# A change to a kernel

A Trainium2 kernel in raw Bass. Each change is traced through the code before it is run; then its result is given, and at the end why.

## The inputs

From the reference program:

~~~python
D_MODEL = 1024
BATCH = 1
SEQ = 256
DEPTH = 2
HEAD_DIM = 64
HEADS_PER_GROUP = 8
DILATION_GROUPS = ((128, 1), (512, 4), (2048, 16))
N_GROUPS = len(DILATION_GROUPS)
N_ATTN_HEADS = N_GROUPS * HEADS_PER_GROUP
QKV_WIDTH = N_ATTN_HEADS * HEAD_DIM
ATTN_OUT = HEADS_PER_GROUP * HEAD_DIM
CONV_WIDTH = D_MODEL
CONV_K = 3
D_FF = ((8 * D_MODEL // 3) + 127) // 128 * 128
IN_WIDTH = 3 * QKV_WIDTH + 3 * CONV_WIDTH + 2 * D_MODEL
NUM_BUCKETS = 32
MAX_DISTANCE = 2048
BLOCK = 128
N_SUB = 3
EPS = 1e-6
NEG_INF = -1e30
DEPTH_2 = 1
CHUNK = 64
N_HEADS = 16
N_KV_HEADS = 4
WINDOW = 128
WINDOW_CHUNKS = WINDOW // CHUNK
N_BUCKETS = 32
MAX_DISTANCE_2 = 128
LRU_WIDTH = D_MODEL
LRU_BLOCKS = 16
LRU_BLOCK = LRU_WIDTH // LRU_BLOCKS
CONV_WIDTH_2 = 4
LRU_C = 8.0
D_FF_2 = 2816
RMS_EPS = 1e-6
Q_W = N_HEADS * HEAD_DIM
KV_W = N_KV_HEADS * HEAD_DIM
IN_W = Q_W + 2 * KV_W + 2 * LRU_WIDTH
N_BRANCHES = 2
NEG_INF_2 = -1e30
_drawn_inputs = setup_inputs
def setup_inputs(seed=0):
    out = dict(first_inputs(seed))
    for name, value in second_inputs(seed + 1).items():
        if name != "x":
            out[name + "_2"] = value
    return out
def setup_inputs(seed=0):
    import zlib
    import numpy as np
    out = dict(_drawn_inputs(seed))
    spreads = {}
    factors = {'rg_a_b_2': 4.374, 'attn_sinks_2': 8.0, 'ffn2_post_g_2': 3.552}
    for name, (base, spread) in spreads.items():
        noise = np.random.default_rng([zlib.crc32(name.encode()), seed]).standard_normal(out[name].shape)
        drawn = base * np.exp(spread * noise) if base else spread * noise
        out[name] = __import__('jax').numpy.asarray(drawn.astype(out[name].dtype))
    for name, factor in factors.items():
        out[name] = (out[name] * factor).astype(out[name].dtype)
    return out
~~~

## The kernel

This version passes the check below. Parts that the changes do not touch are left out, as marked.

~~~python
import itertools
import math
from contextlib import ExitStack
import concourse.bass as bass
from concourse import mybir
F32 = mybir.dt.float32
F32R = mybir.dt.float32r
ALU = mybir.AluOpType
ACT = mybir.ActivationFunctionType
AX = mybir.AxisListType.X
P = 128
T = 256
D = 1024
KC = D // P
FF = 2816
UC = 256
NG = FF // UC
DEPTH = 2
HD = 64
# ... lines 20 to 30 left out
TAIL_AT1, TAIL_AT2 = 30, 14
# ... lines 32 to 57 left out
def slot_tables():
    slot, prev, full, last, free = [], [], [], {}, {}
# ... lines 60 to 81 left out
def ffn_ada(s):
# ... lines 83 to 86 left out
    units = [(p0, u) for u in range(u0, 12 if p1 > p0 else u1)] + [(p1, u) for u in range(u1 if p1 > p0 else 0)]
    units = iter(units)
# ... lines 89 to 101 left out
def stat_events():
    ev = [("n", 0, t) for t in range(2)]
    for s in range(NORMS):
        first = "f" if s == 5 else "p"
# ... lines 106 to 128 left out
def build(nc, a, out):
    ctx = ExitStack()
    with ctx:
        def sb(name, shape, dt=F32, where=None):
            return (where or ctx).enter_context(nc.sbuf_tensor(name, shape, dt))
        def sem(name):
            return ctx.enter_context(nc.semaphore(name))
        scr1 = nc.dram_tensor("bias_lines_1", (24, 384), F32, kind="Internal").ap()
        scr2 = nc.dram_tensor("bias_lines_2", (16, 384), F32, kind="Internal").ap()
        raw = sb("raw", [P, 4, 2048])
        with ExitStack() as r:
            early = sb("early", [P, 6, 2048], F32, r)
# ... lines 141 to 158 stand in the diff
        cs = sb("cs", [P, KC])
        cwl = sb("cwl", [P, 24])
# ... lines 161 to 176 left out
        with ExitStack() as r:
            w3 = sb("w3", [P, 2, 2048], F32R, r)
            ones_w = sb("ones_w", [P, P], F32R, r)
# ... lines 180 to 191 left out
        with ExitStack() as r:
            q1 = sb("q1", [P, 12, T], F32, r)
            k1 = sb("k1", [P, 12, T], F32, r)
            v1 = sb("v1", [P, 2, QKV], F32, r)
        with ExitStack() as r:
            mH1 = sb("mH1", [P, KC, T], F32R, r)
            mL1 = sb("mL1", [P, KC, T], F32R, r)
# ... lines 199 to 206 stand in the diff
                k2s = sb("k2s", [P, 2, T], F32, rr)
                v2 = sb("v2", [P, 2, T], F32, rr)
            with ExitStack() as rr:
                mH2 = sb("mH2", [P, KC, T], F32R, rr)
                mL2 = sb("mL2", [P, KC, T], F32R, rr)
                ya2 = sb("ya2", [P, 512], F32, rr)
                m322 = sb("m322", [P, 512], F32, rr)
        with ExitStack() as r:
            xn_a = sb("xn_a", [P, D], F32, r)
            ub_a = sb("ub_a", [P, KC, P], F32, r)
            ada_b = sb("ada_second", [P, 2 * D], F32, r)
            final_b = sb("final_b", [P, D], F32, r)
            sb("pad_b", [P, D], F32, r)
            xn_b = sb("xn_b", [P, D], F32, r)
            ub_b = sb("ub_b", [P, KC, P], F32, r)
        ada_b = ada_b[:, :].rearrange("p (k f) -> p k f", k=KC)
        xc, gl, ra, ig, lt, lw = (acc[:, i * 512:(i + 1) * 512] for i in range(6))
# ... lines 224 to 241 left out
        hs = f3[:, :].rearrange("p (t f) -> p t f", t=2)
        sg = f1[:, :].rearrange("p (t f) -> p t f", t=2)
        PA = ctx.enter_context(nc.psum_tensor("PA", [P, 1024], F32))
        PB = ctx.enter_context(nc.psum_tensor("PB", [P, 1024], F32))
        PC = ctx.enter_context(nc.psum_tensor("PC", [P, 2048], F32))
        prod = [PA[:, 0:512], PA[:, 512:1024], PC[:, 1536:2048]]
        both = [PA[:, :], PC[:, 0:1024], PC[:, 1024:2048]]
        MOD = PB[:, 512:528]
        SC = PC[:, 0:1024]
        PT = PB[:, 0:768]
        OB = PC[:, 1024:1280]
        OT = PC[:, 1280:1536]
        RA = PB[:, 512:1024]
        RX = PC[:, 1536:2048]
# ... lines 256 to 267 stand in the diff
        ada_full2 = sem("ada_full2")
        ada_in = [sem(f"ada_in{i}") for i in range(4)]
        ada_d, ada_p, ada_used = sem("ada_d"), sem("ada_p"), sem("ada_used")
        first_low = sem("first_low")
        hi_done, lo_done, unit_done = sem("hi_done"), sem("lo_done"), sem("unit_done")
# ... lines 273 to 281 left out
        gate_h, gate_l = sem("gate_h"), sem("gate_l")
# ... lines 283 to 288 left out
        cv_act, c32_done, cH_done = sem("cv_act"), sem("c32_done"), sem("cH_done")
# ... lines 290 to 318 left out
        TAIL1 = [("ga", 0), ("ga", 1), ("ya", 0), ("gc", 0), ("yc", 0), ("gc", 1), ("yc", 1),
                 ("ga", 2), ("ga", 3), ("ya", 1), ("gc", 2), ("yc", 2), ("gc", 3), ("yc", 3)]
        TAIL2 = [(k, j) for j in range(4) for k in ("ga", "gc", "ya", "yc")]
        TAIL2 = TAIL2[:2] + TAIL2[4:5] + TAIL2[2:4] + TAIL2[5:]
# ... lines 323 to 331 left out
        BANK1, BANK2 = tail_banks(TAIL1, True), tail_banks(TAIL2, False)
# ... lines 333 to 343 left out
        def d_ready(eng, s, t, h):
            if (t, h) == (1, 1):
                eng.wait_ge(unit_done, BASE[s] + UNITS[STAGES[s]])
# ... lines 347 to 350 left out
        def _(sp):
# ... lines 352 to 401 left out
            def tail(s, at, units, srcs, wo, ada):
                for n, (kind, j) in enumerate(units):
                    view, c0, w = srcs[kind]
                    load(BASE[s] + at + n, view[:, :, c0 + j * w:c0 + (j + 1) * w])
                    if ada and n - 4 in TAIL_ADA[:-1]:
                        load_ada((ada, 6 + TAIL_ADA.index(n - 4)))
                for j in range(4):
                    load(BASE[s] + at + len(units) + j, wo[:, 2 * j:2 * j + 2, :])
# ... lines 410 to 429 left out
            for u in range(8):
                sp.dma_start(first_ada(u), ada_v[0][:, :, u * UC:(u + 1) * UC])                    .then_inc(raw_full[u] if u < 4 else ada_in[u - 4], 16)
# ... lines 432 to 451 left out
        def _(gp):
# ... lines 453 to 463 left out
            def load_gate(s):
# ... lines 465 to 471 left out
                gp.dma_start(gate_b[:, :], src.to_broadcast([P, D])).then_inc(gb_full, 16)
# ... lines 473 to 477 left out
            gp.dma_start(sinks[:, :], a["attn_sinks_2"].to_broadcast([P, 16])).then_inc(sink_full, 16)
# ... lines 479 to 519 left out
        def _(act):
            A = nc.scalar.activation
            def split(n):
                act.wait_ge(raw_full[n % 3], RAW_FULL[n])
                if PREV[n] >= 0:
                    act.wait_ge(unit_done, finished(PREV[n]))
                A(parts_of(n)[0], raw[:, n % 3, :], ACT.Copy).then_inc(hi_done, 1)
            def after(n):
                act.wait_ge(unit_done, finished(n))
            def ones_wide():
# ... lines 530 to 536 stand in the diff
                ready(0)
                A(f2[:, :], source(0), ACT.Square, accum_out=rowsq[:, E, 0:1]).then_inc(sq_done, 1)
                act.wait_ge(sq_done, next(sums))
                A(rowsq[:, E, 2:3], rowsq[:, E, 0:1], ACT.Identity, scale=k / D,
                  bias=eps[:, (0 if k == 1.0 else 1):(1 if k == 1.0 else 2)]).then_inc(sq_done, 1)
                next(sums)
            def row_second(e, source, ready, k):
# ... lines 544 to 547 left out
                A(rowsq[:, E, 3:4], rowsq[:, E, 1:2], ACT.Sqrt, scale=k / D, bias=rowsq[:, E, 2:3])\
# ... lines 549 to 640 left out
            def ffn(s, fo):
                b = BASE[s]
                def silu(i, t):
# ... lines 644 to 653 left out
                    else:
                        A(sg[:, t, :], pair(i)[:, t * 512:t * 512 + UC], ACT.Silu).then_inc(sil_done, 1)
                def hidden(i):
# ... lines 657 to 659 left out
                    A(by_tile(hid(cH, i)), turned(i), ACT.Copy).then_inc(hH_done, 2)
                def hidden_tile(i, t):
                    act.wait_ge(hT_done, (fo * NG + i) * 2 + t + 1)
                    A(by_tile(hid(cH, i))[:, t], turned(i)[:, t], ACT.Copy).then_inc(hH_done, 1)
# ... lines 664 to 688 left out
            def tick(blk, st0, s0, k, n=4):
                if 1 <= k <= n:
# ... lines 691 to 695 left out
                    A(pT[:, 0:np_ * w], PT[:, 0:np_ * w], ACT.Copy).then_inc(pt_done, 1)
# ... lines 697 to 708 left out
            def chunk_T(n, c, oH):
                act.wait_ge(ot_done, n + 1)
                A(oH[:, c, :], OT, ACT.Copy).then_inc(oh_done, 1)
            def tail(s, at, units, banks, to_gate, gbias, mH, m32, n0, per_chunk):
                b = BASE[s] + at
                for n, (kind, j) in enumerate(units):
                    last = n == len(units) - 1
                    if n == 0:
                        per_chunk()
                    if last:
                        split(b + n + 3)
                    after(b + n)
                    if kind == "yc" and not last:
                        split(b + n + 3)
                    if kind in ("ga", "gc"):
                        dst = to_gate(kind, j)
                        if gbias is None:
                            A(dst[:, :], banks[n], ACT.Sigmoid).then_inc(sg_done, 1)
                        else:
                            for m in range(2):
                                c = gbias + (KC if kind == "ga" else 0) + 2 * j + m
                                i = A(dst[:, m * T:(m + 1) * T], banks[n][:, m * T:(m + 1) * T],
                                      ACT.Sigmoid, bias=vec[:, c:c + 1])
                            i.then_inc(sg_done, 1)
                    elif kind == "yc":
                        act.wait_ge(m32_done, n0 + j + 1)
                        A(mH[:, 2 * j:2 * j + 2, :].rearrange("p c t -> p (c t)"), m32[:, :], ACT.Copy)\
                            .then_inc(mH_done, 1)
                    if last:
                        split(b + n + 4)
                    elif kind != "yc":
                        split(b + n + 3)
                A(spare[:, :], eps[:, 0:1], ACT.Sqrt)
# ... lines 742 to 787 left out
            def mixer(s, l):
                b = BASE[s]
                for n in range(6):
                    after(b + n)
                    if n % 2:
                        for t in range(2):
                            i = A(v1[:, t, n // 2 * 512:(n // 2 + 1) * 512], pair(1 - n // 2 % 2)[:, t * 512:(t + 1) * 512],
                                  ACT.Copy)
                        i.then_inc(v_done, 1)
                    split(b + n + 3)
                for n in range(12):
                    after(b + 6 + n)
                    A((k1 if n % 2 else q1)[:, n // 2 * 2:n // 2 * 2 + 2, :],
                      both[n % 3].rearrange("p (c e t) -> p c e t", c=2, e=2)[:, :, 1, :], ACT.Copy).then_inc(qa_done, 1)
                    split(b + 9 + n)
                    if n == 2:
                        gate_high(s)
# ... lines 805 to 811 stand in the diff
                    conv_high(3)
                for j in range(4):
                    c = b + 18 + 3 * j
                    if j:
                        chunk_T(l * 4 + j - 1, j - 1, oH1)
# ... lines 817 to 821 left out
                    A(f1[:, :], prod[0], ACT.Copy).then_inc(cv_act, 1)
# ... lines 823 to 825 left out
                    A(f2[:, :], prod[1], ACT.Copy).then_inc(cv_act, 1)
# ... lines 827 to 860 left out
            A(k2[:, :, :].rearrange("p c t -> p (c t)"), prod[1], ACT.Copy).then_inc(kq_done, 1)
# ... lines 862 to 873 left out
            def recurrent_gates(j):
# ... lines 875 to 877 left out
                for m in range(2):
                    c = 2 * j + m
                    A(ra[:, m * T:(m + 1) * T], RA[:, m * T:(m + 1) * T], ACT.Sigmoid,
                      bias=vec[:, V_BA + c:V_BA + c + 1])
                    g = A(ig[:, m * T:(m + 1) * T], RX[:, m * T:(m + 1) * T], ACT.Sigmoid,
                          bias=vec[:, V_BX + c:V_BX + c + 1])
                g.then_inc(lru_a, 1)
            def lru(j, stage):
                if stage == 0:
                    act.wait_ge(lru_v, 6 * j + 1)
                    A(lt, lw, ACT.Tanh, scale=-1.0)
                    A(ra, lw, ACT.Exp).then_inc(lru_a, 1)
                elif stage == 1:
                    act.wait_ge(lru_v, 6 * j + 3)
# ... lines 892 to 898 stand in the diff
            for hu in range(2 * len(SPREAD)):
                t, c, u = tick_of(hu), chunk_of(hu), hu // 2 - 1
                j, i = divmod(hu - 2, 6)
                if i == 4 and 0 <= j < 4:
# ... lines 903 to 905 left out
                    A(gl, prod[(1, 0, 1, 0)[j]], ACT.Copy).then_inc(gc_done, 1)
                if t is not None:
                    tick(2, 32, 0, t, STEPS)
                if c is not None:
                    chunk_T(8 + c, c, oH2)
# ... lines 911 to 938 left out
        def _(dve):
            V = nc.vector
            def split(n):
                dve.wait_ge(hi_done, n + 1)
                h, l = parts_of(n)
                V.tensor_tensor(l, raw[:, n % 3, :], h.bitcast(F32), ALU.subtract).then_inc(lo_done, 1)
            def low_part(n, half):
                h, l = parts_of(n)
                c = slice(half * 1024, (half + 1) * 1024)
                dve.wait_ge(hi_done, n + 1)
                i = V.tensor_tensor(l[:, c], raw[:, n % 3, c], h[:, c].bitcast(F32), ALU.subtract)
                if half:
                    i.then_inc(lo_done, 1)
                else:
                    i.then_inc(first_low, 1)
            def after(n):
# ... lines 955 to 961 stand in the diff
                for k in range(1, KC):
                    dve.drain()
                    i = V.scalar_tensor_tensor(o, w[:, k, :], cs[:, k:k + 1], o, ALU.mult, ALU.add)
                i.then_inc(done, 1)
            def ada(unit):
                if unit is None:
                    return
                n = ada_no(*unit)
                if n in TWICE:
                    dve.wait_ge(ada_full2, (TWICE.index(n) + 1) * 16)
                    ada_unit(unit[1] * UC, ada_b, ada_used)
                else:
                    dve.wait_ge(raw_full[3], ada_full(n) * 16)
                    ada_unit(unit[1] * UC, raw[:, 3, :].rearrange("p (k f) -> p k f", k=KC), ada_used)
# ... lines 976 to 1030 left out
            def add_gated(s, t, halves=(0, 1)):
                for h in halves:
                    xh = x[:, t, h * 512:(h + 1) * 512]
# ... lines 1034 to 1040 left out
            def final_norm(t):
# ... lines 1042 to 1044 left out
                for h in range(2):
                    xh = x[:, t, h * 512:(h + 1) * 512]
# ... lines 1047 to 1055 left out
            def post_added(s, t, between=None):
                rs = recip(("p", s, t))
                for h, f in enumerate((f1, f3)):
                    xh = x[:, t, h * 512:(h + 1) * 512]
                    V.scalar_tensor_tensor(xh, f[:, :], rs, xh, ALU.mult, ALU.add).then_inc(x_done, 1)
# ... lines 1061 to 1127 left out
            def ffn(s, fo, first=None):
# ... lines 1129 to 1143 left out
                def low_tile(i, t):
                    dve.wait_ge(hH_done, (fo * NG + i) * 2 + t + 1)
                    V.tensor_tensor(by_tile(hid(cL, i))[:, t], turned(i)[:, t], by_tile(hid(cH, i))[:, t].bitcast(F32),
                                    ALU.subtract).then_inc(hL_done, 1)
# ... lines 1148 to 1233 left out
            def tail(s, at, units, banks, to_gate, mH, mL, m32, ya, wide, n0, sg0, per_chunk, ada_):
                sgn = sg0
                b = BASE[s] + at
                for n, (kind, j) in enumerate(units):
                    if ada_ is not None and n in TAIL_ADA:
                        ada((ada_, 5 + TAIL_ADA.index(n)))
                    if n == 0:
                        per_chunk()
                    after(b + n)
                    if kind in ("ga", "gc"):
                        sgn = sgn + 1
                    elif kind == "ya":
                        dve.wait_ge(sg_done, sgn)
                        if wide:
                            for e in range(2):
                                V.tensor_tensor(ya[:, e * 512:(e + 1) * 512], banks[n][:, e * 512:(e + 1) * 512],
                                                to_gate("ga", e)[:, :], ALU.mult)
                        else:
                            V.tensor_tensor(ya[:, :], banks[n], to_gate("ga", j)[:, :], ALU.mult)
                    else:
                        dve.wait_ge(sg_done, sgn)
                        V.tensor_tensor(m32[:, :], banks[n], to_gate("gc", j)[:, :], ALU.mult)
                        dve.drain()
                        e = (j % 2) if wide else 0
                        V.tensor_tensor(m32[:, :], m32[:, :], ya[:, e * 512:(e + 1) * 512], ALU.add)\
                            .then_inc(m32_done, 1)
                        split(b + n + 3)
                        dve.wait_ge(mH_done, n0 + j + 1)
                        V.tensor_tensor(mL[:, 2 * j:2 * j + 2, :].rearrange("p c t -> p (c t)"), m32[:, :],
                                        mH[:, 2 * j:2 * j + 2, :].rearrange("p c t -> p (c t)").bitcast(F32),
                                        ALU.subtract).then_inc(mL_done, 1)
                        dve.wait_ge(mL_done, n0 + j + 1)
                    if kind != "yc":
                        split(b + n + 3)
                split(b + len(units) + 3)
# ... lines 1269 to 1310 left out
            def mixer(s, l):
# ... lines 1312 to 1327 left out
                def conv(j, taps):
                    for tap in taps:
                        if tap == 0:
                            for m in range(2):
                                V.tensor_scalar(f3[:, m * T:(m + 1) * T], cpad[:, m, 2:2 + T],
# ... lines 1333 to 1335 left out
                        for m in range(2):
                            V.scalar_tensor_tensor(f3[:, m * T:(m + 1) * T], cpad[:, m, 2 + tap:2 + tap + T],
                                                   cwl[:, tap * 8 + 2 * j + m:tap * 8 + 2 * j + m + 1],
                                                   f3[:, m * T:(m + 1) * T], ALU.mult, ALU.add)
                    if taps[-1] == 2:
                        dve.drain()
# ... lines 1342 to 1349 stand in the diff
                    conv(3, (0, 1, 2))
                    conv_low(3)
                for j in range(4):
                    c = b + 18 + 3 * j
                    if j:
                        chunk_T(l * 4 + j - 1, j - 1, oH1, oL1)
# ... lines 1356 to 1413 left out
            def lru(j, stage):
# ... lines 1415 to 1421 left out
                elif stage == 1:
                    dve.wait_ge(lru_a, 3 * j + 2)
                    V.tensor_tensor(lw, ra, ra, ALU.mult)
                    dve.drain()
                    V.scalar_tensor_tensor(lw, lw, 1.0, lt, ALU.add, ALU.mult).then_inc(lru_v, 1)
                elif stage == 2:
# ... lines 1428 to 1430 left out
                    for m in range(2):
                        V.tensor_tensor_scan(lw[:, m * T:(m + 1) * T], ra[:, m * T:(m + 1) * T],
                                             lt[:, m * T:(m + 1) * T], 0.0, ALU.mult, ALU.add)
                    dve.drain()
                    dve.wait_ge(gl_done, j + 1)
# ... lines 1436 to 1443 stand in the diff
                V.tensor_copy(cpad[:, :, 4:], prod[1 - j % 2].rearrange("p (c t) -> p c t", c=2)).then_inc(cp_done, 1)
                if c is not None:
                    chunk_T(8 + c, c, oH2, oL2)
                dve.drain()
                for m in range(2):
                    c = 2 * j + m
                    V.tensor_scalar(xc[:, m * T:(m + 1) * T], cpad[:, m, 1:1 + T],
# ... lines 1451 to 1453 left out
            def taps2(j, taps):
                for tap in taps:
                    dve.drain()
                    for m in range(2):
                        c = V_CONV2 + 8 * tap + 2 * j + m
                        i = V.scalar_tensor_tensor(xc[:, m * T:(m + 1) * T], cpad[:, m, 1 + tap:1 + tap + T],
# ... lines 1460 to 1462 left out
            for hu in range(2 * len(SPREAD)):
# ... lines 1464 to 1480 left out
                if i == 0 and j == 4 and c is not None:
                    chunk_T(8 + c, c, oH2, oL2)
                if hu % 2 == 1 and u >= 0:
                    split(b + 6 + u)
                if i == 3 and c is not None:
                    chunk_T(8 + c, c, oH2, oL2)
# ... lines 1487 to 1489 left out
            tail(7, TAIL_AT2 + 3, TAIL2[3:], BANK2[3:], gate_home2, mH2, mL2, m322, ya2, False, 8, 19, last_chunks,
# ... lines 1491 to 1493 left out
        @block.tensor
        def _(pe):
# ... lines 1496 to 1506 stand in the diff
                MM(o, xh, wl[:, c0:c0 + w], start=False, stop=False, skip_group_check=True)
                return MM(o, xh, wh[:, c0:c0 + w], start=False, stop=last, skip_group_check=True)
            def need(Aq, t, k):
# ... lines 1510 to 1524 stand in the diff
                wh, wl = parts_of(n)
# ... lines 1526 to 1532 stand in the diff
                i.then_inc(unit_done, 1)
            def wide(n, o, kh, t, first, last, Aq=None, mid=None):
# ... lines 1535 to 1539 left out
                for e in range(2):
                    if halves and e:
                        arrive(n)
                    for kk in (0, 1) if e == 0 else (2, 3):
                        k = 4 * kh + kk
                        if Aq is not None:
                            need(Aq, t, k)
                        i = tok3(o, n, kk * 512, 512, tile_of(nh, k, t), tile_of(nl, k, t),
                                 first and kk == 0, last and kk == 3)
# ... lines 1549 to 1551 left out
            def mods(p, part):
                pe.wait_ge(ada_used, ada_no(p, 7) + 1)
                for c in range(4 * part, 4 * part + 4):
                    i = MM(MOD[:, c:c + 1], acc[:, c * P:(c + 1) * P], ones[:, 0:1], start=True, stop=True)
                if part == 3:
                    i.then_inc(mod_done, 1)
            def gate_sums(p):
# ... lines 1559 to 1567 stand in the diff
                src = x[:, t, :] if bare else norm_tiles(Aq)[0]
                for h in range(2):
                    if bare:
# ... lines 1571 to 1573 left out
                    for c in range(4 * h, 4 * h + 4):
                        i = nc.tensor.transpose(PC[:, t * D + c * P:t * D + (c + 1) * P], src[:, c * P:(c + 1) * P],
                                                ident[:, :])
                    i.then_inc(tn_done, 1)
            def ffn(s, fo, first=None):
                b = BASE[s]
                def up(i, kh, t, Aq=None, mid=None):
                    n = b + up_unit(i, kh)
                    m = wide(n, pair(i)[:, t * 512:(t + 1) * 512], kh, t, kh == 0, kh == 1, Aq, mid)
                    if t:
                        m.then_inc(unit_done, 1)
# ... lines 1585 to 1591 left out
                def down(i, t, h):
# ... lines 1593 to 1598 left out
                    if (t, h) == (1, 1):
                        m.then_inc(unit_done, 1)
# ... lines 1601 to 1643 left out
            def tick(blk, st0, s0, k, v, taken=None, n=4):
                if k < n:
# ... lines 1646 to 1649 left out
                    for g, (qt, qc, p0, kt, kc, _) in enumerate(parts(blk, s)):
                        c0 = g * w if blk == 1 else g * 512 + 256 - w
# ... lines 1652 to 1654 left out
                if 1 <= k <= n:
# ... lines 1656 to 1660 left out
                    for b in range(len(parts(blk, s)) * nb):
                        c0 = b * P if blk == 1 else b // nb * (width(s) + 1) + b % nb * P
                        i = nc.tensor.transpose(PT[:, b * P:(b + 1) * P], S[:, s % 2, c0:c0 + P], ident[:, :])
                    i.then_inc(t_done, 1)
                if 2 <= k:
# ... lines 1666 to 1669 left out
                    if taken is not None:
                        pe.wait_ge(ol_done, taken)
                    nb = width(s) // P
                    ps = parts(blk, s)
                    for g in range(len(ps)):
                        for kb in range(nb):
                            lone = blk == 2
                            c0 = (s % 2) * P + (g * HD if lone else 0)
                            i = MM(OB[:, c0:c0 + HD], pT[:, (g * nb + kb) * P:(g * nb + kb + 1) * P],
                                   v[:, kb, ps[g][5]:ps[g][5] + HD],
                                   start=(kb == 0 and (lone or g == 0)),
                                   stop=(kb == nb - 1 and (lone or g == len(ps) - 1)), skip_group_check=True)
                    i.then_inc(av_done, 1)
            def chunk_T(n, ring, o_need):
                pe.wait_ge(o_done, o_need)
                if n is not None:
                    pe.wait_ge(ol_done, n)
# ... lines 1687 to 1706 stand in the diff
                    arrive(b + j)
                    pe.wait_ge(mL_done, n0 + j + 1)
                    for h in range(2):
                        for kk in range(2):
                            m = tok3(PC[:, t * D + h * 512:t * D + (h + 1) * 512], b + j, kk * D + h * 512, 512,
                                     tile_of(mH, 2 * j + kk, t), tile_of(mL, 2 * j + kk, t),
                                     j == 0 and kk == 0, j == 3 and kk == 1)
                        if j == 3 and (t, h) != (1, 1):
                            m.then_inc(d_done, 1)
                    if t:
                        m.then_inc(unit_done, 1)
# ... lines 1718 to 1731 left out
            MM(PA[:, 512:512 + KC], crow[:, :], ident[0:KC, 0:KC], start=True, stop=True).then_inc(c_turned, 1)
# ... lines 1733 to 1760 left out
            def bias_lines():
# ... lines 1762 to 1765 left out
                MM(PC[0:16, 1536:1920], relt2[:, :], oneh2[:, :], start=True, stop=True).then_inc(lines_mm, 1)
            def mixer(s, l):
                b = BASE[s]
                def value(n, t, Aq=None, mid=None):
                    m = wide(b + n, pair(1 - n // 2 % 2)[:, t * 512:(t + 1) * 512], n % 2, t, n % 2 == 0, n % 2 == 1,
                             Aq, mid)
                    if t:
                        m.then_inc(unit_done, 1)
# ... lines 1774 to 1790 left out
                pe.wait_ge(gate_rdy, s + 1)
                for j in range(4):
# ... lines 1793 to 1810 stand in the diff
                mixer(3 * l + 1, l)
                ffn(3 * l + 2, 2 * l + 1)
            ffn(6, 4)
            b = BASE[7]
            def values2(t, Aq):
                arrive(b)
                for k in range(KC):
                    need(Aq, t, k)
                    m = tok3(prod[0][:, t * UC:(t + 1) * UC], b, k * UC, UC, tile_of(nh, k, t), tile_of(nl, k, t),
                             k == 0, k == KC - 1)
                return m
# ... lines 1822 to 1829 stand in the diff
                elif u == 13:
                    pe.wait_ge(lru_a, 3 * 3 + 1)
# ... lines 1832 to 1839 left out
            for hu in range(2 * len(SPREAD)):
                u, m = divmod(hu, 2)
                t, c, k, o = tick_of(hu), chunk_of(hu), b + 3 + u, prod[(u + 1) % 2 if u < 13 else 2]
                if m == 0:
                    arrive(k)
                    if u != 1:
                        bank_free(u)
# ... lines 1847 to 1854 stand in the diff
                    if t == 0:
                        pe.wait_ge(ks_done, 1)
# ... lines 1857 to 1859 left out
                for j in range(4):
                    if hu == CONV_AT[j] + 2:
# ... lines 1862 to 1864 left out
                        for e in range(2):
                            MM(RA[:, e * T:(e + 1) * T], wrg[:, 0, 2 * j + e, :], xc[:, e * T:(e + 1) * T],
                               start=True, stop=True, skip_group_check=True)
                            g = MM(RX[:, e * T:(e + 1) * T], wrg[:, 1, 2 * j + e, :], xc[:, e * T:(e + 1) * T],
                                   start=True, stop=True, skip_group_check=True)
# ... lines 1870 to 1886 stand in the diff
    def bucket1(dist):
        d = np.maximum(dist, 1).astype(np.float32)
# ... lines 1889 to 1919 left out
~~~

## The check

Each version is built for the chip and then run in the instruction-level simulator with its race detector on. The run must end, and the outputs must be finite and agree with the reference within bounds. A version can fail by a data race, a semaphore race, a deadlock, NaN or inf, wrong values, a read of memory that it has not written, or a refusal by the build. The simulator fills memory that was never written with NaN and refuses most reads of bytes that still belong to an earlier tile.

## Change 1, to the kernel above

~~~diff
--- before.py
+++ after.py
@@ -141,18 +141,18 @@
         hi = sb("hi", [P, 3, 2048], F32R)
         lo = sb("lo", [P, 3, 2048], F32R)
         x = sb("x", [P, 2, D])
-        nn = sb("nn", [P, 2, KC, T], F32R)
-        nl, nh = nn[:, 0, :, :], nn[:, 1, :, :]
+        nn = sb("nn", [P, KC, 2, T], F32R)
+        nl, nh = nn[:, :, 0, :], nn[:, :, 1, :]
         acc = sb("acc", [P, 3 * D])
-        cH = sb("cH", [P, KC, T], F32R)
-        cL = sb("cL", [P, KC, T], F32R)
+        cc = sb("cc", [P, KC, 2, T], F32R)
+        cL, cH = cc[:, :, 0, :], cc[:, :, 1, :]
         gate_b = sb("gate_b", [P, D])
         f1 = sb("f1", [P, 512])
         f2 = sb("f2", [P, 512])
         f3 = sb("f3", [P, 512])
         cpad = sb("cpad", [P, 2, T + 4])
-        oH1 = sb("oH1", [P, 4, T], F32R)
-        oL1 = sb("oL1", [P, 4, T], F32R)
+        o1 = sb("o1", [P, 4, 2, T], F32R)
+        oL1, oH1 = o1[:, :, 0, :], o1[:, :, 1, :]
         ident = sb("ident", [P, P])
         ones = sb("ones", [P, 1])
         vec = sb("vec", [P, 384])
@@ -199,8 +199,8 @@
             ya1 = sb("ya1", [P, 1024], F32, r)
             m321 = sb("m321", [P, 512], F32, r)
         with ExitStack() as r:
-            oH2 = sb("oH2", [P, KC, T], F32R, r)
-            oL2 = sb("oL2", [P, KC, T], F32R, r)
+            o2 = sb("o2", [P, KC, 2, T], F32R, r)
+            oL2, oH2 = o2[:, :, 0, :], o2[:, :, 1, :]
             with ExitStack() as rr:
                 q2 = sb("q2", [P, KC, T], F32, rr)
                 k2 = sb("k2", [P, 2, T], F32, rr)
@@ -256,12 +256,13 @@
         def first_ada(u):
             home = raw[:, u, :] if u < 4 else early[:, (1, 2, 4, 5)[u - 4], :]
             return home.rearrange("p (k f) -> p k f", k=KC)
-        gate_hi = oH1[:, :, :].rearrange("p c t -> p (c t)")
-        gate_lo = oL1[:, :, :].rearrange("p c t -> p (c t)")
+        gate_sum = acc[:, 2 * D:3 * D].rearrange("p (c t) -> p c t", c=4)
         def pair(i):
             return PB if i % 2 else PA
         def turned(i):
             return pair(i)[:, :].rearrange("p (t x) -> p t x", t=2)[:, :, 0:UC].rearrange("p t (f q) -> p t f q", f=2)
+        def split2(v):
+            return v.rearrange("p (c t) -> p c t", c=2)
         def by_tile(h):
             return h.rearrange("p f (t q) -> p t f q", t=2)
         raw_full = [sem(f"raw_full{i}") for i in range(4)]
@@ -530,7 +531,7 @@
                 A(ones_w[:, :], ident[:, :], ACT.Identity, scale=0.0, bias=1.0).then_inc(ones_rdy, 1)
             def gate_high(p):
                 act.wait_ge(ada_used, ada_no(p, 11) + 1)
-                A(gate_hi, acc[:, 2 * D:3 * D], ACT.Copy).then_inc(gate_h, 1)
+                A(oH1, gate_sum, ACT.Copy).then_inc(gate_h, 1)
             sums = itertools.count(1)
             def row_first(e, source, ready, k):
                 E = STAT[e]
@@ -805,7 +806,7 @@
                 st0 = l * STEPS
                 def conv_high(j):
                     act.wait_ge(c32_done, l * 4 + j + 1)
-                    A(cH[:, 2 * j:2 * j + 2, :].rearrange("p c t -> p (c t)"), f3[:, :], ACT.Copy)\
+                    A(cH[:, 2 * j:2 * j + 2, :], split2(f3[:, :]), ACT.Copy)\
                         .then_inc(cH_done, 1)
                 def last_chunk():
                     chunk_T(l * 4 + 3, 3, oH1)
@@ -892,7 +893,7 @@
                     A(lt, lw, ACT.Sqrt).then_inc(lru_a, 1)
                 else:
                     act.wait_ge(lru_v, 6 * j + 5)
-                    A(cH[:, 2 * j:2 * j + 2, :].rearrange("p c t -> p (c t)"), lw, ACT.Copy).then_inc(cH_done, 1)
+                    A(cH[:, 2 * j:2 * j + 2, :], split2(lw), ACT.Copy).then_inc(cH_done, 1)
             def gelu(j):
                 act.wait_ge(gc_done, j + 1)
                 A(gl, gl, ACT.Gelu_apprx_tanh).then_inc(gl_done, 1)
@@ -955,7 +956,7 @@
                 dve.wait_ge(unit_done, finished(n))
             def gate_low(p):
                 dve.wait_ge(gate_h, p + 1)
-                V.tensor_tensor(gate_lo, acc[:, 2 * D:3 * D], gate_hi.bitcast(F32), ALU.subtract).then_inc(gate_l, 1)
+                V.tensor_tensor(oL1, gate_sum, oH1.bitcast(F32), ALU.subtract).then_inc(gate_l, 1)
             def ada_unit(col, w, done):
                 o = acc[:, col:col + UC]
                 V.tensor_scalar(o, w[:, 0, :], cs[:, 0:1], None, ALU.mult)
@@ -1342,8 +1343,7 @@
                         V.tensor_tensor(f3[:, :], f3[:, :], f1[:, :], ALU.mult).then_inc(c32_done, 1)
                 def conv_low(j):
                     dve.wait_ge(cH_done, l * 4 + j + 1)
-                    V.tensor_tensor(cL[:, 2 * j:2 * j + 2, :].rearrange("p c t -> p (c t)"), f3[:, :],
-                                    cH[:, 2 * j:2 * j + 2, :].rearrange("p c t -> p (c t)").bitcast(F32),
+                    V.tensor_tensor(cL[:, 2 * j:2 * j + 2, :], split2(f3[:, :]), cH[:, 2 * j:2 * j + 2, :].bitcast(F32),
                                     ALU.subtract)
                 def last_chunk():
                     chunk_T(l * 4 + 3, 3, oH1, oL1)
@@ -1436,8 +1436,7 @@
                     V.tensor_tensor(lw, lw, gl, ALU.mult).then_inc(lru_v, 1)
                 else:
                     dve.wait_ge(cH_done, 8 + j + 1)
-                    V.tensor_tensor(cL[:, 2 * j:2 * j + 2, :].rearrange("p c t -> p (c t)"), lw,
-                                    cH[:, 2 * j:2 * j + 2, :].rearrange("p c t -> p (c t)").bitcast(F32),
+                    V.tensor_tensor(cL[:, 2 * j:2 * j + 2, :], split2(lw), cH[:, 2 * j:2 * j + 2, :].bitcast(F32),
                                     ALU.subtract).then_inc(lru_v, 1)
             def conv2(j, c):
                 after(b + 3 + 3 * j)
@@ -1496,11 +1495,11 @@
             MM = nc.tensor.matmul
             def arrive(n):
                 pe.wait_ge(lo_done, n + 1)
-            def mm3(o, n, c0, w, xh, xl, first, last):
+            def mm2(o, n, c0, w, xs, kk, first, last):
                 wh, wl = parts_of(n)
-                MM(o, wh[:, c0:c0 + w], xl, start=first, stop=False, skip_group_check=True)
-                MM(o, wl[:, c0:c0 + w], xh, start=False, stop=False, skip_group_check=True)
-                return MM(o, wh[:, c0:c0 + w], xh, start=False, stop=last, skip_group_check=True)
+                MM(o, wl[:, c0:c0 + w], xs[:, kk, 1, :], start=first, stop=False, skip_group_check=True)
+                return MM(o.unsqueeze(1).to_broadcast([P, 2, T]), wh[:, c0:c0 + w], xs[:, kk, :, :],
+                          start=False, stop=last, skip_group_check=True)
             def tok3(o, n, c0, w, xh, xl, first, last):
                 wh, wl = parts_of(n)
                 MM(o, xl, wh[:, c0:c0 + w], start=first, stop=False, skip_group_check=True)
@@ -1510,15 +1509,14 @@
                 pe.wait_ge(nl_done, Aq * 8 + t * 4 + k // 2 + 1)
             def tile_of(v, k, t):
                 return v[:, k, t * P:(t + 1) * P]
-            def half(n, o, m, xh, xl, nk=KC, cw=UC):
+            def half(n, o, m, xs, nk=KC, cw=UC):
                 for kk in range(nk):
-                    i = mm3(o[:, m * T:(m + 1) * T], n, kk * cw + m * P, P, xh[:, kk, :], xl[:, kk, :],
-                            kk == 0, kk == nk - 1)
+                    i = mm2(o[:, m * T:(m + 1) * T], n, kk * cw + m * P, P, xs, kk, kk == 0, kk == nk - 1)
                 return i
-            def unit(n, o, xh, xl, nk=KC, cw=UC):
+            def unit(n, o, xs, nk=KC, cw=UC):
                 arrive(n)
                 for m in range(cw // P):
-                    i = half(n, o, m, xh, xl, nk, cw)
+                    i = half(n, o, m, xs, nk, cw)
                 i.then_inc(unit_done, 1)
             def unit_both(n, o):
                 arrive(n)
@@ -1526,7 +1524,7 @@
                 for m in range(2):
                     for kk in range(KC):
                         c = slice(kk * UC + m * P, kk * UC + (m + 1) * P)
-                        MM(o[:, m * 512:(m + 1) * 512].rearrange("p (e t) -> p e t", e=2), wh[:, c], nn[:, :, kk, :],
+                        MM(o[:, m * 512:(m + 1) * 512].rearrange("p (e t) -> p e t", e=2), wh[:, c], nn[:, kk, :, :],
                            start=kk == 0, stop=False, skip_group_check=True)
                         i = MM(o[:, m * 512:m * 512 + T], wl[:, c], nh[:, kk, :], start=False, stop=kk == KC - 1,
                                skip_group_check=True)
@@ -1559,9 +1557,9 @@
                 pe.wait_ge(gate_l, p + 1)
                 pe.wait_ge(ones_rdy, (p + 1) // 3 + 1)
                 for h in range(2):
-                    o, c = PB[:, h * 512:(h + 1) * 512], slice(h * 512, (h + 1) * 512)
-                    MM(o, ones_w[:, :], gate_lo[:, c], start=True, stop=False, skip_group_check=True)
-                    i = MM(o, ones_w[:, :], gate_hi[:, c], start=False, stop=True, skip_group_check=True)
+                    o, c = split2(PB[:, h * 512:(h + 1) * 512]), slice(2 * h, 2 * h + 2)
+                    MM(o, ones_w[:, :], oL1[:, c, :], start=True, stop=False, skip_group_check=True)
+                    i = MM(o, ones_w[:, :], oH1[:, c, :], start=False, stop=True, skip_group_check=True)
                 i.then_inc(gate_mm, 1)
             def turn_x(Aq, t):
                 bare = Aq - 1 in BARE
@@ -1687,20 +1685,20 @@
                 for t in range(2):
                     i = nc.tensor.transpose(OT[:, t * P:(t + 1) * P], otok[:, ring, t, :], ident[:, :])
                 i.then_inc(ot_done, 1)
-            def tail(s, at, units, banks, oH, oL, wide_, first_unit, nka, taken, first_yc=None):
+            def tail(s, at, units, banks, oo, wide_, first_unit, nka, taken, first_yc=None):
                 for n, (kind, j) in enumerate(units):
                     k = BASE[s] + at + n
                     if n == 0:
                         first_unit(k, banks[n])
                     elif kind in ("ga", "gc"):
-                        unit(k, banks[n], nh, nl)
+                        unit(k, banks[n], nn)
                     elif kind == "ya":
                         pe.wait_ge(ol_done, taken)
-                        unit(k, banks[n], oH, oL, nk=nka, cw=512 if wide_ else UC)
+                        unit(k, banks[n], oo, nk=nka, cw=512 if wide_ else UC)
                     elif j == 0 and first_yc is not None:
                         first_yc(k, banks[n])
                     else:
-                        unit(k, banks[n], cH, cL)
+                        unit(k, banks[n], cc)
             def out_proj(s, mH, mL, n0):
                 b = BASE[s] + UNITS[STAGES[s]] - 4
                 def part(j, t):
@@ -1793,18 +1791,18 @@
                     c = b + 18 + 3 * j
                     for u in range(3):
                         arrive(c + u)
-                        half(c + u, prod[u], 0, nh, nl)
+                        half(c + u, prod[u], 0, nn)
                         if u == 0 and j:
                             chunk_T(l * 4 + j - 1 if j > 1 else None, (j - 1) % 2, st0 + 4 * j)
                         if j == 0 and u < 2:
                             pe.wait_ge(qk_done, 12 * l + 11 + u)
                         tick(1, st0, 4 * j, 2 * u, v1, l * 4 + j if j else None)
-                        half(c + u, prod[u], 1, nh, nl).then_inc(unit_done, 1)
+                        half(c + u, prod[u], 1, nn).then_inc(unit_done, 1)
                         tick(1, st0, 4 * j, 2 * u + 1, v1)
                 def first_unit(k, o):
-                    unit(k, o, nh, nl)
+                    unit(k, o, nn)
                     chunk_T(l * 4 + 3, 1, st0 + 16)
-                tail(s, TAIL_AT1, TAIL1, BANK1, oH1, oL1, True, first_unit, 4, l * 4 + 4)
+                tail(s, TAIL_AT1, TAIL1, BANK1, o1, True, first_unit, 4, l * 4 + 4)
                 out_proj(s, mH1, mL1, l * 4)
             for l in range(DEPTH):
                 ffn(3 * l, 2 * l, None if l else bias_lines)
@@ -1822,8 +1820,8 @@
             values2(0, 7)
             turn_x(7, 1)
             values2(1, 7).then_inc(unit_done, 1)
-            unit(b + 1, prod[1], nh, nl)
-            unit(b + 2, prod[2], nh, nl)
+            unit(b + 1, prod[1], nn)
+            unit(b + 2, prod[2], nn)
             def bank_free(u):
                 if u == 0:
                     pe.wait_ge(kq_done, 1)
@@ -1847,8 +1845,7 @@
                 for kk in range(KC):
                     if kk == KC // 2 and c is not None:
                         chunk_T(8 + c if c else None, c % 2, 32 + 2 * c + 2)
-                    i = mm3(o[:, m * T:(m + 1) * T], k, kk * UC + m * P, P, nh[:, kk, :], nl[:, kk, :],
-                            kk == 0, kk == KC - 1)
+                    i = mm2(o[:, m * T:(m + 1) * T], k, kk * UC + m * P, P, nn, kk, kk == 0, kk == KC - 1)
                 if m == 1:
                     i.then_inc(unit_done, 1)
                 if t is not None:
@@ -1870,17 +1867,16 @@
                         g.then_inc(rg_mm, 1)
             def first_unit(k, o):
                 pe.wait_ge(ol_done, 16)
-                unit(k, o, oH2, oL2)
+                unit(k, o, o2)
             def first_recurrent(k, o):
                 arrive(k)
                 for m in range(2):
                     for kk in range(KC):
                         if m == 0 and kk == 6:
                             pe.wait_ge(lru_v, 6 * 4)
-                        i = mm3(o[:, m * T:(m + 1) * T], k, kk * UC + m * P, P, cH[:, kk, :], cL[:, kk, :],
-                                kk == 0, kk == KC - 1)
+                        i = mm2(o[:, m * T:(m + 1) * T], k, kk * UC + m * P, P, cc, kk, kk == 0, kk == KC - 1)
                 i.then_inc(unit_done, 1)
-            tail(7, TAIL_AT2 + 3, TAIL2[3:], BANK2[3:], oH2, oL2, False, first_unit, KC, 16, first_recurrent)
+            tail(7, TAIL_AT2 + 3, TAIL2[3:], BANK2[3:], o2, False, first_unit, KC, 16, first_recurrent)
             out_proj(7, mH2, mL2, 8)
             ffn(8, 5)
 def _bias_tables(np):
~~~

### Trace

1. The hunks in order:
 - Allocation: `nn` goes from `[P, 2, KC, T]` to `[P, KC, 2, T]`. `cH`/`cL` become views of `cc`, and `oH1`/`oL1` become views of `o1`, with low at index 0 and high at index 1.
 - `oH2`/`oL2` become views of `o2`.
 - `gate_hi`/`gate_lo` go; `gate_sum` (a view of `acc`) and `split2` come.
 - ACT: `gate_high`, `conv_high` and the last `lru` stage write 3-D views.
 - DVE: `gate_low`, `conv_low` and the last `lru` stage do the same.
 - PE: `mm3` (three matmuls) becomes `mm2` (two matmuls, the second with a repeated output). `half`, `unit` and `tail` take the packed tensor.
 - `unit_both` indexes `nn[:, kk, :, :]`. `gate_sums` uses `split2(PB...)` and `oL1`/`oH1`.
 - Call sites in `mixer`, the two calls `unit(b + 1, ...)` and `unit(b + 2, ...)`, the `hu` loop, `first_unit`, `first_recurrent` and the `tail(7, ...)` call.
 No semaphore wait or increment is altered.

2. Space. `nn` is 2·8·256·4 = 16384 bytes per partition before and after. `cH`+`cL` is 8192+8192, and `cc` is 16384. `oH1`+`oL1` is 4096+4096, and `o1` is 8192. `o2` is 16384, as the pair was. Later allocations start where they did, so the overlays made with `ExitStack` keep their offsets. No growth.

3. Views. `cH = cc[:, :, 1, :]` has shape [128, 8, 256] with steps 512 and 1. `cH[:, 2*j:2*j+2, :]` is [128, 2, 256], and its two runs are no longer adjacent, so the old merge `"p c t -> p (c t)"` is impossible. Both printed merges of `cH` on ACT and both sets on DVE are replaced with `split2(f3[:, :])` or `split2(lw)`, [128, 2, 256]. Element order agrees: c·256+t on either side. `lw` is `acc[:, 2560:3072]`, 512 wide, so it splits evenly. `mH`/`mL` keep their own tensors and their merges. `by_tile` splits only the last dimension, which stays unit-step. `hid` is among the lines left out.

4. Gate path. `gate_sum` is `acc[:, 2048:3072]` as c=4, t=256. `A(oH1, gate_sum, ACT.Copy)` matches [128, 4, 256]. `gate_low` waits `gate_h >= p+1` and writes `oL1` in the same shape. `gate_sums` waits `gate_l`, then for h=0 takes `oL1[:, 0:2, :]`, 512 columns, into `split2(PB[:, 0:512])`; for h=1 chunks 2:4 into columns 512:1024. Each matmul fills exactly one bank. Column h·512+(c%2)·256+t receives gate element c·256+t, the old mapping. Closed.

5. Can merging high and low into one tensor open a race? ACT writes `cH` chunks while DVE writes `cL` chunks; the bytes of index 0 and index 1 never coincide. In the feed-forward, `hidden_tile(i, 1)` writes t=1 of the high part while `low_tile(i, 0)` may write t=0 of the low part: again disjoint bytes, though their spans now interleave. Interleaved spans existed before: t=0 and t=1 of one `cH` are interleaved across f. Exact bytes leave no new conflict.

6. Does PE now read a part earlier than before? The old first matmul read `xl`; the new first reads `wl` and `xs[:, kk, 1, :]`, the high part; the second reads both parts at once. Within `unit`, `arrive(n)` precedes all of them, and no wait stood between the three old matmuls. In `first_recurrent`, `lru_v >= 24` precedes the kk=6 matmuls for m=0, so chunk 3 (kk 6, 7), both parts, lies behind it. For `o2`, `ol_done >= 16` stands before `unit(k, o, o2)`; for `o1`, `ol_done >= taken` stands before the `ya` units. No wait moved behind a read.

7. `unit_both`: `nn[:, kk, :, :]` is [128, 2, 256] with e=0 low and e=1 high, exactly the old `nn[:, :, kk, :]`. The output halves agree, and ACT still takes e=1.

8. The new arithmetic in `mm2`. For o = `prod[0][:, 0:256]`, kk=0:
 - first matmul: `wl`·xh into the 256 columns, `start=True`;
 - second: `wh` against [xl | xh], 512 moving columns, into `o.unsqueeze(1).to_broadcast([P, 2, T])`, so output steps are 0 (count 2) and 1 (count 256).
 Each column is named twice in one matmul, once with `wh`·xl and, 256 columns later, with `wh`·xh. The intended sum is wl·xh + wh·xl + wh·xh, the same three products as `mm3`.

9. Do the accumulate bits permit that? The first matmul with start clears the bank's bits, then sets the bits of its 256 columns. The second has `start=False`, so both visits find the bit set and should add. The Trainium skill's PSUM page states that such a matmul adds where the bit is set, element by element, and its TensorE page that columns stream one per cycle. Had the start flag been on the repeated write, the result would have been doubtful; it is on the plain matmul. For kk=1..7 the bits remain set.

10. Does a start in one half destroy the other half? For m=1, `start` clears the bits of the whole 2 KiB bank, columns 0:256 included. By then m=0 has finished kk=7, and only bits, not data, are cleared. The same separation holds in the mixer, where half 0 and half 1 are separate calls, with ticks between them using `SC`, `PT` and `OB`. For the `ya` unit with cw=512, the outputs are m=0..3 of a 1024-wide region, each 256 columns inside one bank.

11. Is the operand legal? The moving count is 2·256 = 512, the limit. The output touches 256 fp32 columns of one bank, partition dimension first. Moving and output shapes are both [128, 2, 256]. `to_broadcast` is already used in this kernel, though on DMA sources. The DMA page's warning on repeated destinations concerns DMA writes, not PE accumulation; for a zero step in a matmul's output the Trainium skill does not say. If a repeated visit replaced rather than added, `wh`·xl would drop out of every such unit, and so would the products summed before it: finite, wrong values. The printed element-by-element rule points to addition.

12. Call sites: all printed uses of `half`, `unit`, `tail` and `mm2` pass one packed tensor with the low part at 0. `nh`/`nl`, `cH`/`cL` remain defined for `tok3`, whose `tile_of(v, k, t)` slices 128 contiguous elements. No printed use of `mm3` or `gate_hi` remains.

13. Weighing: layout, waits, space and bank flags close. The riskiest new access is the zero-step PSUM output in `mm2`; what closes it is `start=first` on the plain `wl` matmul, which sets the bits, and `start=False` on the repeated one. The residual danger is wrong values from a lost `wh`·xl, then a refusal of the zero step. The forecast is a pass, with that doubt kept.

Verdict before the run: it passes the check (chance of passing: 66 in 100).

### Result

The version was refused by the build.

~~~text
AssertionError: Matmult output 0 (PA): the access pattern [[1024, 128], [0, 2], [1, 256]] ([step, count] pairs, steps in elements) names some elements more than once. No semaphore wait can go between two writes of one instruction, and bass does not define which of them stays (an accumulating DMA loses additions). Name each element once, or split the instruction into several, each waiting for the one before to complete.
  line 1809, in _: mixer(3 * l + 1, l)
  line 1794, in mixer: half(c + u, prod[u], 0, nn)
  line 1514, in half: i = mm2(o[:, m * T:(m + 1) * T], n, kk * cw + m * P, P, xs, kk, kk == 0, kk == nk - 1)
  line 1501, in mm2: return MM(o.unsqueeze(1).to_broadcast([P, 2, T]), wh[:, c0:c0 + w], xs[:, kk, :, :],
~~~

## Why change 1 failed

Another version passed the same check. Against the failing version (the hunks that bear on the fault; 5 others are left out):

~~~diff
--- before.py
+++ after.py
@@ -1495,11 +1495,11 @@
             MM = nc.tensor.matmul
             def arrive(n):
                 pe.wait_ge(lo_done, n + 1)
-            def mm2(o, n, c0, w, xs, kk, first, last):
+            def mm3(o, n, c0, w, xh, xl, first, last):
                 wh, wl = parts_of(n)
-                MM(o, wl[:, c0:c0 + w], xs[:, kk, 1, :], start=first, stop=False, skip_group_check=True)
-                return MM(o.unsqueeze(1).to_broadcast([P, 2, T]), wh[:, c0:c0 + w], xs[:, kk, :, :],
-                          start=False, stop=last, skip_group_check=True)
+                MM(o, wh[:, c0:c0 + w], xl, start=first, stop=False, skip_group_check=True)
+                MM(o, wl[:, c0:c0 + w], xh, start=False, stop=False, skip_group_check=True)
+                return MM(o, wh[:, c0:c0 + w], xh, start=False, stop=last, skip_group_check=True)
             def tok3(o, n, c0, w, xh, xl, first, last):
                 wh, wl = parts_of(n)
                 MM(o, xl, wh[:, c0:c0 + w], start=first, stop=False, skip_group_check=True)
@@ -1509,14 +1509,15 @@
                 pe.wait_ge(nl_done, Aq * 8 + t * 4 + k // 2 + 1)
             def tile_of(v, k, t):
                 return v[:, k, t * P:(t + 1) * P]
-            def half(n, o, m, xs, nk=KC, cw=UC):
+            def half(n, o, m, xh, xl, nk=KC, cw=UC):
                 for kk in range(nk):
-                    i = mm2(o[:, m * T:(m + 1) * T], n, kk * cw + m * P, P, xs, kk, kk == 0, kk == nk - 1)
+                    i = mm3(o[:, m * T:(m + 1) * T], n, kk * cw + m * P, P, xh[:, kk, :], xl[:, kk, :],
+                            kk == 0, kk == nk - 1)
                 return i
-            def unit(n, o, xs, nk=KC, cw=UC):
+            def unit(n, o, xh, xl, nk=KC, cw=UC):
                 arrive(n)
                 for m in range(cw // P):
-                    i = half(n, o, m, xs, nk, cw)
+                    i = half(n, o, m, xh, xl, nk, cw)
                 i.then_inc(unit_done, 1)
             def unit_both(n, o):
                 arrive(n)
~~~

The second matmul of `mm2` writes to `o.unsqueeze(1).to_broadcast([P, 2, T])`. With `o` 256 columns of `PA`, that is the pattern in the message, [[1024, 128], [0, 2], [1, 256]]: 128 partitions, then a step of 0 taken twice, then 256 columns. One instruction therefore names 512 output elements over 256 addresses per partition, each of them twice: once for `wh` times the low part, once for `wh` times the high part.

The rule comes from the message: the builder refuses an output pattern that names an element more than once, since no wait can go between two writes of one instruction. `start=False` does not exempt the matmul. The first call met is `half(c + u, prod[u], 0, nn)` in `mixer`, reached while the program is traced.

The repair brings back `mm3`, with three matmuls into plain `o`, and passes `xh` and `xl` separately through `half`, `unit`, `tail` and the direct calls. Every output then names each column once, and the three products are accumulated by separate instructions. That removes the refused operand rather than hiding it. The packed tensors `nn`, `cc`, `o1` and `o2` stay in the passing version, so the layout was not the cause.

On a chip. The build refuses this version, so no program exists and nothing reaches a chip.

The trace in hindsight. Step 11 went wrong. The trace had reached the operand itself, "output steps are 0 (count 2) and 1 (count 256)", in step 8; step 11 then set aside the repeated-destination warning as one about DMA writes and rested on the bits rule for PSUM. That rule says what a matmul does where a bit is set; it does not say that an output may name an element twice. The precedent offered, `to_broadcast` on DMA sources, concerns reads, and the DMA page itself allows a source to repeat while telling the author to name each destination element once.

The printed line showed the difference: every other printed matmul output names each column once, and `unit_both` sends its two halves to separate columns with `e=2`. Steps 9 and 13 treated the start flag as what closes the risk, which it could not for a refusal over the pattern. Step 13 also ranked wrong values above a refusal.

To carry over. When a change gives a matmul a broadcast output to fold two products into one instruction, check whether the output pattern has a zero step with a count above 1: the builder refuses it, whatever the accumulate flags say.
